# A change to a kernel

A Trainium2 kernel in raw Bass. Each change is traced through the code before it is run; then its result is given, and at the end why.

## The inputs

From the reference program:

~~~python
D_MODEL = 1024
BATCH = 1
SEQ = 512
DEPTH = 2
N_MEM = 256
HEAD_DIM = 64
ROPE_DIM = HEAD_DIM // 4
ROPE_THETA = 500000.0
RMS_EPS = 1e-6
N_TOK_HEADS = 12
N_MEM_HEADS = 4
MIX_WIDTH = (N_TOK_HEADS + N_MEM_HEADS) * HEAD_DIM
MEM_Q = N_MEM_HEADS * HEAD_DIM
D_FF = ((8 * D_MODEL // 3 + 255) // 256) * 256
Q_BLOCK = 128
DSA_KV_RANK = 128
DSA_NOPE = HEAD_DIM - ROPE_DIM
IDX_HEADS = 8
IDX_DIM = 64
DSA_TOPK_MAX = 256
DSA_COLS = [N_TOK_HEADS * HEAD_DIM, DSA_KV_RANK, ROPE_DIM,
            IDX_HEADS * IDX_DIM, IDX_DIM, IDX_HEADS, MEM_Q]
NSA_GROUPS = 2
NSA_HPG = N_TOK_HEADS // NSA_GROUPS
CMP_LEN = 32
CMP_STRIDE = 16
CMP_HIDDEN = 128
SLC_LEN = 64
SLC_TOP_MAX = 16
WIN = 512
NSA_Q_BLOCK = 64
FORCE_SCORE = 1e9
NSA_KV = NSA_GROUPS * HEAD_DIM
NSA_COLS = [N_TOK_HEADS * HEAD_DIM, NSA_KV, NSA_KV, NSA_KV, NSA_KV, NSA_KV, NSA_KV,
            N_TOK_HEADS * 3, MEM_Q]
N_A = (DEPTH + 1) // 2
N_B = DEPTH // 2
N_MIXERS = 2
N_GLA_LAYERS = (DEPTH + 1) // 2
def setup_inputs(seed=0):
    out = dict(first_inputs(seed))
    for name, value in second_inputs(seed + 1).items():
        if name != "x":
            out[name + "_2"] = value
    return out
def setup_inputs(seed=0):
    import zlib
    import numpy as np
    out = dict(_drawn_inputs(seed))
    spreads = {}
    factors = {'mem_norm': 8.0,
     'dsa_ckv_norm': 4.453,
     'nsa_cmp_pos_k': 64.0,
     'gla_b_gate_up_2': 8.0,
     'swa_sinks_2': 8.0,
     'ffn_norm': 3.913,
     'nsa_cmp_pos_v': 5.606,
     'nsa_cmp_k_w1': 4.038,
     'nsa_cmp_k_w2': 3.84}
    for name, (base, spread) in spreads.items():
        noise = np.random.default_rng([zlib.crc32(name.encode()), seed]).standard_normal(out[name].shape)
        drawn = base * np.exp(spread * noise) if base else spread * noise
        out[name] = __import__('jax').numpy.asarray(drawn.astype(out[name].dtype))
    for name, factor in factors.items():
        out[name] = (out[name] * factor).astype(out[name].dtype)
    return out
~~~

## The kernel

This version passes the check below. Parts that the changes do not touch are left out, as marked.

~~~python
from collections import namedtuple
from contextlib import ExitStack
import numpy as np
import concourse.bass as bass
from concourse import mybir
F32 = mybir.dt.float32
F32R = mybir.dt.float32r
BF16 = mybir.dt.bfloat16
I32 = mybir.dt.int32
ALU = mybir.AluOpType
ACT = mybir.ActivationFunctionType
AX = mybir.AxisListType
P = 128
SEQ, D, N_MEM, DEPTH = 512, 1024, 256, 2
KT = D // P
TT = SEQ // P
HD, ROPE = 64, 16
TOK_HEADS, MEM_HEADS = 12, 4
RANK, IDX_HEADS, IDX_DIM, TOPK = 128, 8, 64, 128
D_FF, D_FF2 = 2816, 4096
FT = D_FF // P
HALF_FT = D_FF2 // P // 2
N_CMP = (SEQ - 32) // 16 + 1
CMP_PAIRS = 16
GLA_HEADS, GLA_CHUNK = 4, 64
N_CHUNK = SEQ // GLA_CHUNK
# ... lines 27 to 31 left out
RING = 4
RAW = 2
AHEAD = RING - 1
GAINS = ["attn0", "attn1", "ffn0", "ffn1", "final", "mem0", "mem1", "mixpre0", "mixpre1", "mixpost0",
# ... lines 36 to 42 stand in the diff
GLA_QK = ["gk0", "gk1", "gq0", "gq1", "gk2", "gk3", "gq2", "gq3"]
def inverse_of(job):
# ... lines 45 to 79 left out
JOBS = plan()
OWN = {f"{prefix}.{j}": 2 + j % 4 for prefix in ("cat0", "cat1", "scat") for j in range(KT)}
OWN["sq0"] = 2
# ... lines 83 to 90 stand in the diff
    if _name not in OWN:
        JOB[_name] = len(JOB)
# ... lines 93 to 114 left out
FIRST = {
# ... lines 116 to 129 left out
def numbered(kind):
    groups, n = [], UNIT0[kind]
    for places in groups_of(kind):
        units, start = [], 0
        for head, qt, branch in places:
            end = start + P * len(key_tiles(kind, qt))
# ... lines 136 to 145 left out
SWA_START = [sum(P * len(key_tiles("swa", before)) for before in range(qt)) for qt in range(TT + 1)]
# ... lines 147 to 150 left out
def program(nc, A):
    with ExitStack() as ctx:
        def sb(name, shape, dt=F32, where=ctx):
            return where.enter_context(nc.sbuf_tensor(name, shape, dt))
        def sem(name):
            return ctx.enter_context(nc.semaphore(name))
# ... lines 157 to 164 left out
            k_dsa = [sb(f"k_dsa_{part}", [P, SEQ], F32R, s) for part in ("hi", "lo")]
# ... lines 166 to 192 left out
        with ExitStack() as s:
            q1 = sb("q1", [P, 6, SEQ], where=s)
            qmem1 = sb("qmem1", [P, 2, SEQ], where=s)
            k_nsa = [sb(f"k_nsa_{part}", [P, 4, SEQ], F32R, s) for part in ("hi", "lo")]
            v_nsa = sb("v_nsa", [P, TT, 4, HD + 1], where=s)
            gates = sb("gates", [P, TT, 3 * TOK_HEADS], where=s)
# ... lines 199 to 216 left out
            with ExitStack() as s2:
                cmp_w1 = [sb(f"cmp_w1{c}", [P, CMP_PAIRS, P], where=s2) for c in "kv"]
                cmp_x = [sb(f"cmp_x{c}", [P, CMP_PAIRS, 2, N_CMP], where=s2) for c in "kv"]
# ... lines 220 to 226 stand in the diff
            gla_hi = sb("gla_hi", [P, KT, SEQ], F32R, s)
            gsilu = sb("gsilu", [P, KT, SEQ], where=s)
            gla_mask = sb("gla_mask", [P, P], I32, s)
            k_inv = sb("k_inv", [P, 4, SEQ], where=s)
# ... lines 231 to 237 stand in the diff
                g_exp = sb("g_exp", [P, SEQ], where=s2)
                g_inv = sb("g_inv", [P, SEQ], where=s2)
                g_end = sb("g_end", [P, SEQ], where=s2)
                g_reset = sb("g_reset", [P, SEQ], where=s2)
            with ExitStack() as s2:
                k_endT = sb("k_endT", [P, 2, TT, P], where=s2)
                state = sb("state", [P, 2, N_CHUNK - 1, 2 * P], where=s2)
                attT = sb("attT", [P, 2, TT, P], where=s2)
# ... lines 246 to 250 left out
            k_swa = [sb(f"k_swa_{part}", [P, 2, SEQ], F32R, s) for part in ("hi", "lo")]
# ... lines 252 to 264 left out
        with ExitStack() as s:
            h_hi = sb("h_hi", [P, KT, SEQ], F32R, s)
            h_lo = sb("h_lo", [P, KT, SEQ], F32R, s)
# ... lines 268 to 274 left out
        diag = sb("diag", [P, SEQ])
        spare = sb("spare", [P, SEQ])
        w_raw = sb("w_raw", [P, RAW, KT * P])
        w_hi = sb("w_hi", [P, RING, KT * P], F32R)
        w_lo = sb("w_lo", [P, RING, KT * P], F32R)
        ident = sb("ident", [P, P])
# ... lines 281 to 297 left out
        oscale = sb("oscale", [P, 9])
# ... lines 299 to 304 stand in the diff
        relu_l, weighed, rope_t0 = sq, [sqacc, spare], tmp
        prob, probT = tmp, sq
        bank = [ctx.enter_context(nc.psum_tensor(f"bank{b}", [P, SEQ], F32)) for b in range(8)]
# ... lines 308 to 328 left out
        rstd_late = spare
        x_root_bank, gate_bank = bank[5], bank[2:5] + bank[6:7]
# ... lines 331 to 335 left out
        def by_chunk(t):
            return t.rearrange("p (n c) -> p n c", n=N_CHUNK)
# ... lines 338 to 353 left out
        raw_loaded = [sem(f"raw_loaded{b}") for b in range(RAW)]
        hi_ready, lo_ready = sem("hi_ready"), sem("lo_ready")
        chunks_used = sem("chunks_used")
        small_done = sem("small_done")
        evacuated = [sem(f"evacuated{b}") for b in range(2)]
# ... lines 359 to 364 left out
        late_sum, late_inverse, swa_biased = sem("late_sum"), sem("late_inverse"), sem("swa_biased")
# ... lines 366 to 372 stand in the diff
        x_added, x_summed, x_moved = sem("x_added"), sem("x_summed"), sem("x_moved")
# ... lines 374 to 395 left out
        g_absed, g_logged, g_cummed, g_exped, g_ended, g_gated = (sem("g_absed"), sem("g_logged"), sem("g_cummed"),
# ... lines 397 to 403 stand in the diff
        dve_step, act_step = sem("dve_step"), sem("act_step")
        mean_made = sem("mean_made")
        relu_done, stored = sem("relu_done"), sem("stored")
        def col(name, k=0):
            n = GAINS.index(name) * KT + k if name in GAINS else len(GAINS) * KT + EXTRA.index(name)
            return cols[:, n:n + 1]
        def wait_evacuated(eng, name, later=0):
            n = JOB[name]
            eng.wait_ge(evacuated[n % 2], n // 2 + 1 + later)
        def wait_product(eng, name, later=0):
            chunks = dict(JOBS)[name]
            if chunks:
                eng.wait_ge(chunks_used, CHUNK[name] + chunks + later)
            else:
                eng.wait_ge(small_done, SMALL[name] + 1)
        def of(name):
            return bank[OWN[name] if name in OWN else JOB[name] % 2]
# ... lines 421 to 489 left out
        def _(pool):
            def rest(t, per=0, i=0):
# ... lines 492 to 498 stand in the diff
                loops = (end - t) // RING
                if loops:
                    with pool.Fori(0, loops) as i:
                        for u in range(RING):
                            rest(t + u, RING, i)
                for t in range(t + loops * RING, end):
                    rest(t)
            def memory_queries_scaled(l, queries, rstd):
                for pair in range(2):
                    wait_evacuated(pool, f"qmem{l}.{pair}")
                    nc.gpsimd.tensor_tensor(queries[:, pair, :], queries[:, pair, :], rstd[:, :], ALU.mult).then_inc(mem_q_scaled, 1)
# ... lines 510 to 547 left out
            def norms(start, names):
                for name in names:
                    end = CHUNK[FIRST[name]] + AHEAD
# ... lines 551 to 579 left out
            end = CHUNK["wo0.0"] + AHEAD
# ... lines 581 to 587 left out
            end = CHUNK["wo1.0"] + AHEAD
# ... lines 589 to 599 left out
            end = CHUNK["mix1.0"] + AHEAD
# ... lines 601 to 613 left out
        def _(pe):
            def bank_free(n, per=0, i=0):
                if per or n >= 2:
                    pe.wait_ge(evacuated[n % 2], n // 2 + per // 2 * i)
            def chunk_ready(t, per=0, i=0):
                pe.wait_ge(lo_ready, t + 1 + per * i)
# ... lines 620 to 675 left out
            def slot(t, k, width=P):
                return (w_hi[:, t % RING, k * P:k * P + width], w_lo[:, t % RING, k * P:k * P + width])
            def column_tile(name, hs=(h_hi, h_lo), n=SEQ, last=True, norm=None, gla=False):
                t = CHUNK[name]
                bank_free(JOB[name])
                chunk_ready(t)
                for k in range(0 if norm else KT):
                    if gla:
                        pe.wait_ge(go_split, k + 1)
                    r = three(of(name)[:, 0:n], slot(t, k), (hs[0][:, k, :], hs[1][:, k, :]), k == 0, last and k == KT - 1)
                if norm:
                    r = after_norm(of(name)[:, 0:n], t, hs, norm)
                if last:
                    r.then_inc(chunks_used, 1)
            def first_column_tiles():
# ... lines 691 to 703 left out
                nc.tensor.matmul(of("kx")[:, :], slot(t, KT - 1)[0], h_lo[:, KT - 1, :], start=False, stop=True).then_inc(chunks_used, 1)
                t = CHUNK["qidx0"]
                pe.wait_ge(hi_ready, t + 1)
                for k in range(KT):
                    nc.tensor.matmul(of("qidx0")[:, :], slot(t, k)[0], h_hi[:, k, :], start=k == 0, stop=False)
                    nc.tensor.matmul(of("qidx0")[:, :], slot(t, k)[0], h_lo[:, k, :], start=False, stop=False)
# ... lines 710 to 715 stand in the diff
                assert t % RING < RING - 1
                bank_free(JOB[name])
                chunk_ready(t + 1)
# ... lines 719 to 724 left out
                r.then_inc(*((chunks_used, 2) if chunks else (small_done, 1)))
            def to_tokens(name, tile):
                job = f"{name}T"
                bank_free(JOB[job])
                if name != "widx":
                    wait_evacuated(pe, name)
                if name == "sv":
                    pe.wait_ge(swa_biased, 2)
                for a in range(TT):
                    r = nc.tensor.transpose(of(job)[:, a * P:(a + 1) * P], tile[:, a * P:(a + 1) * P], ident[:, :])
                r.then_inc(small_done, 1)
            def rounded(name, k):
                pe.wait_ge(gain_rounded, KT * GAINED.index(name) + k + 1)
            def normed(name, k):
# ... lines 739 to 806 left out
            def group_scores(unit):
                rows, l, pair = slice(HD * (unit.head % 2), HD * (unit.head % 2) + HD), int(unit.kind == "mem1"), unit.head // 2
                queries, out = slice(unit.qt * P, (unit.qt + 1) * P), score_bank[unit.n % 4]
# ... lines 810 to 825 left out
            def group_transposes(unit):
# ... lines 827 to 829 left out
                for n in range(len(key_tiles(unit.kind, unit.qt))):
                    part = slice(n * P, (n + 1) * P)
# ... lines 832 to 882 left out
            def compressed_transposes(p):
# ... lines 884 to 886 left out
                for hh in range(2):
                    part = slice(hh * P, (hh + 1) * P)
# ... lines 889 to 1051 left out
            def around(name, middle):
                t = CHUNK[name]
                bank_free(JOB[name])
                chunk_ready(t)
                for k in range(KT):
                    if k in middle:
                        middle[k]()
                    r = three(of(name)[:, :], slot(t, k), (h_hi[:, k, :], h_lo[:, k, :]), k == 0, k == KT - 1)
                r.then_inc(chunks_used, 1)
# ... lines 1061 to 1137 left out
            for l in range(DEPTH):
                if l == 1:
# ... lines 1140 to 1163 left out
                    nc.tensor.matmul(of("cmp_k")[:, 0:2 * N_CMP], cmp_w2k[:, :], cmp_hk[:, :], start=True, stop=True).then_inc(small_done, 1)
# ... lines 1165 to 1169 left out
                    r.then_inc(small_done, 1)
# ... lines 1171 to 1173 left out
                    column_tile("q1.5")
                    rope("q1.2")
                    token_tiles("vsw.a", 0, (0, 1))
# ... lines 1177 to 1186 stand in the diff
                    for p in range(2):
                        compressed_scores(p)
# ... lines 1189 to 1198 left out
                    def first_group_scores(half):
                        if half == 0:
                            pe.wait_ge(cmp_shifted, TOK_HEADS // 2)
                            pe.wait_ge(q_split, 24)
                        else:
                            pe.wait_ge(cmp_out, TOK_HEADS - 2)
# ... lines 1205 to 1207 left out
                    pe.wait_ge(cmp_moved, TOK_HEADS // 2)
                    pe.wait_ge(cmp_out, TOK_HEADS)
                    attention_by_groups(1)
                concat(l, f"cat{l}", f"mem{l}", UNIT0[f"mem{l}"] + 16, f"wo{l}.0", (cat_hi, cat_lo))
                for j in range(1, KT):
# ... lines 1213 to 1219 stand in the diff
                for a in range(TT):
# ... lines 1221 to 1225 left out
            for k in range(KT):
                if k == 6:
                    inverse_late("mixpre0")
                r = three(of("gk0")[:, :], slot(t, k), (h_hi[:, k, :], h_lo[:, k, :]), k == 0, k == KT - 1)
            r.then_inc(chunks_used, 1)
            column_tile("gk1")
            inverse_late("x")
# ... lines 1233 to 1239 stand in the diff
            around("gk2", {4: lambda: gate_logits(3)})
            for name in GLA_QK[5:]:
                column_tile(name)
# ... lines 1243 to 1245 left out
            def gla_keys(h):
                pe.wait_ge(g_gated, 3 * h + 3)
                name = f"gket{h}"
                bank_free(JOB[name])
                for a in range(TT):
# ... lines 1251 to 1309 stand in the diff
                    gla_turn(h)
            for l in range(DEPTH):
                if l == 1:
# ... lines 1313 to 1319 left out
                    r.then_inc(chunks_used, 1)
# ... lines 1321 to 1366 left out
        def _(act):
# ... lines 1368 to 1382 left out
            def move(name, out, src=None, func=ACT.Copy, **how):
                product(name)
                nc.scalar.activation(out, of(name)[:, 0:SEQ] if src is None else src, func, **how).then_inc(evacuated[JOB[name] % 2], 1)
# ... lines 1386 to 1393 left out
            def round_gained(name):
                b = AFTER_ADD.index(name)
                def rounded(k):
# ... lines 1397 to 1704 left out
            for l in range(DEPTH):
                if l == 1:
# ... lines 1707 to 1747 left out
                    def values(name, first):
# ... lines 1749 to 1764 left out
                    r.then_inc(evacuated[JOB["gatesT"] % 2], 1)
# ... lines 1766 to 1768 left out
                for j in range(KT):
                    split_ahead(CHUNK[f"wo{l}.{j}"])
                    wait_evacuated(act, f"wo{l}.{j}")
                    nc.scalar.activation(h_hi[:, j, :], x[:, j, :], ACT.Identity, scale=col(f"ffn{l}", j)).then_inc(gain_rounded, 1)
# ... lines 1773 to 1776 left out
            act.dma_start(w_gate[:, :], A["w_gate"]).then_inc(gla_in, 16)
            act.dma_start(gla_mask[:, :], A["gla_mask"]).then_inc(gla_in, 16)
            move("glr", glr[:, :])
# ... lines 1780 to 1786 stand in the diff
                nc.scalar.activation(g_ab[:, :], gate_bank[h][:, :], ACT.Abs, bias=col(f"gla_b{h}")).then_inc(g_absed, 1)
                act.wait_ge(g_absed, h + 1)
# ... lines 1789 to 1794 stand in the diff
                nc.scalar.activation(g_inv[:, :], g_cum[:, :], ACT.Exp, scale=-1.0 / GATE_NORM).then_inc(g_exped, 1)
                act.wait_ge(g_diffed, h + 1)
                nc.scalar.activation(g_end[:, :], g_end[:, :], ACT.Exp, scale=1.0 / GATE_NORM).then_inc(g_exped, 1)
            def gla_values(h, part):
                name, first = f"gv{h}.{part}", 2 * (part == "b")
                product(name)
                for n in range(2):
                    r = nc.scalar.activation(gv[:, first + n, 2 * h * P:(2 * h + 2) * P], of(name)[:, n * 2 * P:(n + 1) * 2 * P], ACT.Identity,
                                             scale=mean_sq[:, first + n:first + n + 1])
                r.then_inc(evacuated[JOB[name] % 2], 1)
            for name in GLA_QK:
# ... lines 1806 to 1820 stand in the diff
                if stage == "gate":
                    product(f"gg{h}")
                    wait_evacuated(act, f"gg{h}")
                    nc.scalar.activation(gsilu[:, h, :], gsilu[:, h, :], ACT.Silu).then_inc(g_silu, 1)
# ... lines 1825 to 1838 left out
                    nc.scalar.activation(root[:, 0:TT], psum_p[:, 0:TT], ACT.Sqrt, bias=eps[:, 0:1], scale=1.0 / (2 * P)).then_inc(go_rooted, 1)
# ... lines 1840 to 1846 stand in the diff
                    split_ahead(CHUNK["sk"])
# ... lines 1848 to 1899 left out
        def _(dve):
# ... lines 1901 to 1933 left out
            def rope(name, tables=(rope_c, rope_s)):
                raw, out, t = rope_tile(name)
# ... lines 1936 to 2004 left out
            def group_output(stream, k):
# ... lines 2006 to 2010 left out
                if kind == "nsa":
                    step_of = units[2].qt - qt
                    gate = gates[:, qt:units[2].qt + 1:step_of, 3 * head + 1:3 * head + 3]
# ... lines 2014 to 2056 left out
            def compressed_output(p):
# ... lines 2058 to 2061 left out
                for hh in range(2):
                    gate = gates[:, :, 3 * (2 * p + hh):3 * (2 * p + hh) + 1]
# ... lines 2064 to 2098 left out
            def concat(prefix, n):
                hi, lo = concat_of(n)
# ... lines 2101 to 2133 left out
            def up_relu(l, half):
                n0, t0 = JOB[f"mup{l}{half}.0"], CHUNK[f"mup{l}{half}.0"]
                c0, r0 = 2 * FT + HALF_FT * (2 * l + half), HALF_FT * (2 * l + half)
# ... lines 2137 to 2147 left out
            def down(prefix, per_tile, step_, name, dst, add):
# ... lines 2149 to 2152 left out
                def tiles(i, last=False):
                    for j in range(step_):
# ... lines 2155 to 2159 left out
                        if name in ("attn1", "final"):
# ... lines 2161 to 2163 left out
                            hi, lo = (part[:, bass.ds(step_ * i + j, 1), :].rearrange("p a n -> p (a n)") for part in (h_hi, h_lo))
# ... lines 2165 to 2247 left out
            def rest_of_rotated(j):
                dve.wait_ge(q_rounded, 2 * j + 2)
                for part, hi, lo in both_heads("dsa", j, of(f"q0.{j}")):
                    nc.vector.scalar_tensor_tensor(lo, part, SCALE, hi.bitcast(F32), ALU.mult, ALU.subtract).then_inc(q_split, 1)
# ... lines 2252 to 2264 left out
            attention_by_groups(0)
# ... lines 2266 to 2271 stand in the diff
                    def windows(name, c):
                        wait_evacuated(dve, name)
                        for g in range(2):
                            rows = slice(HD * g, HD * g + HD)
                            for half in range(2):
# ... lines 2277 to 2280 left out
                                nc.vector.tensor_tensor(out, win, pos, ALU.add).then_inc(cmp_built, 1)
# ... lines 2282 to 2317 left out
                for j in range(KT):
                    name = f"wo{l}.{j}"
                    wait_product(dve, name)
                    nc.vector.tensor_tensor(x[:, j, :], x[:, j, :], of(name)[:, :], ALU.add).then_inc(evacuated[JOB[name] % 2], 1)
# ... lines 2322 to 2327 left out
            dve.wait_ge(late_inverse, SPREAD.index("mixpre0") + 1)
# ... lines 2329 to 2337 stand in the diff
                dve.wait_ge(g_absed, h + 1)
                nc.vector.tensor_scalar(g_la[:, :], gate_bank[h][:, :], col(f"gla_b{h}"), 0.0, ALU.add, ALU.min).then_inc(g_cummed, 1)
# ... lines 2340 to 2346 stand in the diff
                nc.vector.tensor_tensor(g_la[:, :], g_la[:, :], g_ab[:, :], ALU.subtract).then_inc(g_cummed, 1)
                dve.wait_ge(g_cummed, 3 * h + 2)
                nc.vector.tensor_tensor_scan(g_cum[:, :], g_reset[:, :], g_la[:, :], 0.0, ALU.mult, ALU.add).then_inc(g_cummed, 1)
                dve.wait_ge(g_cummed, 3 * h + 3)
                cum = g_cum[:, :].rearrange("p (n c) -> p n c", c=GLA_CHUNK)
                last = cum[:, :, GLA_CHUNK - 1:GLA_CHUNK].to_broadcast([P, N_CHUNK, GLA_CHUNK])
                nc.vector.tensor_tensor(g_end[:, :].rearrange("p (n c) -> p n c", c=GLA_CHUNK), last, cum, ALU.subtract).then_inc(g_diffed, 1)
                dve.wait_ge(g_exped, 3 * h + 2)
                nc.vector.tensor_copy(decay[:, h, :], g_exp[:, :].rearrange("p (n c) -> p n c", c=GLA_CHUNK)[:, :, GLA_CHUNK - 1])
                nc.vector.scalar_tensor_tensor(queries, queries, float(P) ** -0.5, by_chunk(g_exp[:, :]), ALU.mult, ALU.mult).then_inc(g_gated, 1)
                nc.vector.tensor_tensor(k_inv[:, h, :], gk[:, h, :], g_inv[:, :], ALU.mult).then_inc(g_gated, 1)
# ... lines 2358 to 2360 left out
            for h in range(4):
                gla_gate(h)
                for k in (2 * h, 2 * h + 1):
                    nc.vector.scalar_tensor_tensor(x[:, k, :], x[:, k, :], col("final", k), x_root_bank[:, :], ALU.mult, ALU.mult).then_inc(x_normed, 1)
            dve.wait_ge(x_normed, KT)
            dve.wait_ge(gla_in, 32)
# ... lines 2367 to 2374 stand in the diff
                    dve.wait_ge(gds_ready, done + 1)
                    if n:
                        dve.wait_ge(state_made, done)
                        ins = nc.vector.scalar_tensor_tensor(state[:, h % 2, n, :], state[:, h % 2, n - 1, :], decay[:, h, n:n + 1], state_bank(n),
                                                             ALU.mult, ALU.add)
                    else:
                        ins = nc.vector.tensor_copy(state[:, h % 2, 0, :], state_bank(n))
                    ins.then_inc(state_made, 1)
            def gla_scale(h):
# ... lines 2384 to 2386 left out
                if h:
                    wait_product(dve, f"got{h - 1}.1")
                for j in range(2):
                    nc.vector.tensor_tensor(by_values(tmp[:, j, :]), by_values(go_bank[j][:, :]),
                                            inv_root[:, 2 * j:2 * j + 2].unsqueeze(2).to_broadcast([P, 2, 2 * P]), ALU.mult).then_inc(go_scaled, 1)
            def gla_norm(h):
                for j in range(2):
# ... lines 2394 to 2401 stand in the diff
                nc.vector.tensor_tensor(gsilu[:, h, :], of(name)[:, :], rstd_late[:, :], ALU.mult).then_inc(evacuated[JOB[name] % 2], 1)
            def gla_split(h):
                for j in range(2):
                    k = 2 * h + j
                    dve.wait_ge(go_rounded, k + 1)
                    nc.vector.tensor_tensor(gla_lo[:, k, :], gsilu[:, k, :], gla_hi[:, k, :].bitcast(F32), ALU.subtract).then_inc(go_split, 1)
# ... lines 2408 to 2420 left out
            for l in range(DEPTH):
                if l == 1:
# ... lines 2423 to 2445 left out
                    last = KT - 1
# ... lines 2447 to 2539 left out
def by_columns(w):
    k, n = w.shape
    pad = -n % P
    if pad:
        w = np.concatenate([w, np.zeros((k, pad), w.dtype)], 1)
    n = (n + pad) // P
    return w.reshape(k // P, P, n, P).transpose(2, 1, 0, 3).reshape(n, P, k)
def by_rows_of(w, per_tile):
    f, n = w.shape
    pad = per_tile * D - f
    if pad:
        w = np.concatenate([w, np.zeros((pad, n), w.dtype)], 0)
    return w.reshape(per_tile, KT, P, n // P, P).transpose(3, 0, 2, 1, 4).reshape(-1, P, D)
def interleave(a, b):
# ... lines 2554 to 2559 stand in the diff
    q, ckv, k_rope, q_idx, k_idx, w_idx, q_mem = np.split(w, np.cumsum([768, 128, 16, 512, 64, 8]).tolist(), 1)
    gap = np.zeros((D, HD - ROPE), w.dtype)
    kx = np.concatenate([k_idx, k_rope, gap[:, 0:16], w_idx, gap[:, 0:24]], 1)
    mem_k, mem_v = ([w[:, half * 2 * P:(half + 1) * 2 * P] for w in v["mem_w_kv"]] for half in range(2))
    out += [by_columns(a) for a in (kx, q_idx, ckv, mem_k[0][:, 0:P], q_mem[:, 0:P], mem_k[0][:, P:], mem_v[0], mem_k[1],
                                      mem_v[1], q, q_mem[:, P:])]
    for l in range(DEPTH):
        if l == 1:
            w = v["nsa_w_in"][0]
# ... lines 2569 to 2575 stand in the diff
        out.append(by_rows_of(v["ffn_w_down"][l], 3))
# ... lines 2577 to 2583 stand in the diff
            q, k, vv = np.split(w, [1024, 1152], 1)
            out += [by_columns(a) for a in (k, vv, q)]
        out.append(by_columns(v["gla_w_out_2"][0] if l == 0 else v["swa_w_out_2"][0]))
# ... lines 2587 to 2611 left out
def lay_out(v):
# ... lines 2613 to 2618 left out
    columns = [vec[n].reshape(KT, P).T for n in GAINS] + [f["dsa_ckv_norm"][0][:, None], f["gla_b_gate_up_2"][0].reshape(4, P).T,
# ... lines 2620 to 2623 left out
    out = {
# ... lines 2625 to 2630 left out
        "sinks": np.broadcast_to(f["swa_sinks_2"][0][None, :], (P, 16)),
        "cmp_w1": np.stack([pairs(f["nsa_cmp_k_w1"][0]), pairs(f["nsa_cmp_v_w1"][0])]),
# ... lines 2633 to 2639 stand in the diff
def build(nc, arrays):
    A = {n[3:]: nc.dram_tensor(n, a.shape, mybir.dt.from_np(a.dtype), kind="ExternalInput").ap() for n, a in arrays.items()}
# ... lines 2642 to 2651 left out
~~~

## The check

Each version is built for the chip and then run in the instruction-level simulator with its race detector on. The run must end, and the outputs must be finite and agree with the reference within bounds. A version can fail by a data race, a semaphore race, a deadlock, NaN or inf, wrong values, a read of memory that it has not written, or a refusal by the build. The simulator fills memory that was never written with NaN and refuses most reads of bytes that still belong to an earlier tile. The race detector takes semaphore waits and drains, with what follows from them, as order. Queue order serves between TensorE's matmuls and transposes, except in the row-tile case below; on another engine it does not order a compute instruction's write after an earlier compute instruction's read, whatever the distance. It also counts as data races, when nothing orders them, two engines on one PSUM bank and 32-partition quadrant, reads included; two matmuls from different row tiles of one tiling mode into one bank and quadrant; and two Pool instructions in which different Q7 cores both read or both write the same 16 partitions, the cores being counted from each operand's start partition. A wait on an engine's compute instruction covers its earlier compute instructions. Most reads of SBUF or PSUM bytes last written under another tensor's name are refused, padding included.

## Change 1, to the kernel above

~~~diff
--- before.py
+++ after.py
@@ -36,7 +36,7 @@
          "mixpost1", "mlppre0", "mlppre1", "mlppost0", "mlppost1", "swa_b_out", "swa_b_q"]
 EXTRA = ["ckv", "gla_b0", "gla_b1", "gla_b2", "gla_b3", "gla_n0", "gla_n1", "swa_bk", "swa_bv"]
 N_COLS = len(GAINS) * KT + len(EXTRA)
-GLA_STAGES = [("gate", 0), ("keys", 0), ("gate", 1), ("states", 0), ("keys", 1), ("gate", 2), ("outputs", 0), ("states", 1), ("keys", 2),
+GLA_STAGES = [("keys", 0), ("gate", 0), ("gate", 1), ("states", 0), ("keys", 1), ("gate", 2), ("outputs", 0), ("states", 1), ("keys", 2),
               ("scale", 0), ("gate", 3), ("turn", 0), ("outputs", 1), ("states", 2), ("keys", 3), ("scale", 1), ("gate", 4), ("turn", 1),
               ("outputs", 2), ("scale", 2), ("states", 3), ("gate", 5), ("turn", 2), ("outputs", 3), ("split", 0), ("scale", 3), ("gate", 6),
               ("split", 1), ("gate", 7), ("turn", 3), ("split", 2), ("split", 3)]
@@ -83,8 +83,10 @@
 OWN["sq1"] = 3
 OWN.update({f"sum.mlppre{l}": 3 for l in range(DEPTH)})
 OWN.update({f"inv.{name}": 2 for name in ("mixpost0", "mlppost0", "mixpost1")})
+OWN.update({f"got{h}.1": 5 for h in range(4)}, gatt0=5)
 OWN.update({f"q0.{j}": 2 + j for j in range(6)}, dsa_k=2, dsa_v=3)
 JOB, CHUNK, SMALL = {}, {}, {}
+NARROW = {"gates": 3 * TOK_HEADS, "glr": 16}
 _chunks = _small = 0
 for _name, _c in JOBS:
     CHUNK[_name], SMALL[_name] = _chunks, _small
@@ -220,7 +222,7 @@
             q_nsa = sb("q_nsa", [P, TOK_HEADS, SEQ], F32R, s)
             rstd_nsa = sb("rstd_nsa", [P, SEQ], where=s)
         with ExitStack() as s:
-            gq = sb("gq", [P, 4, N_CHUNK, 2, GLA_CHUNK], where=s)
+            gq = sb("gq", [P, 4, N_CHUNK, GLA_CHUNK], where=s)
             gk = sb("gk", [P, 4, SEQ], where=s)
             with ExitStack() as s2:
                 gv = sb("gv", [P, TT, D], where=s2)
@@ -231,7 +233,7 @@
             decay = sb("decay", [P, 4, N_CHUNK], where=s)
             with ExitStack() as s2:
                 glr = sb("glr", [P, SEQ], where=s2)
-                w_gate = sb("w_gate", [16, 4 * P], where=s2)
+                w_gate = sb("w_gate", [HD + 16, 4 * P], where=s2)
                 g_ab = sb("g_ab", [P, SEQ], where=s2)
                 g_la = sb("g_la", [P, SEQ], where=s2)
                 g_cum = sb("g_cum", [P, SEQ], where=s2)
@@ -299,6 +301,7 @@
         mean_sq = sb("mean_sq", [P, TT])
         both_gains = sb("both_gains", [P, KT])
         eps_out = sb("eps_out", [P, TT])
+        both_halves = sb("both_halves", [P, NARROW["gates"]])
         root, inv_root = rinv[:, 0:TT], oscale[:, 0:TT]
         def gains_at(name, k):
             return cols[:, bass.ds(GAINS.index(name) * KT + k, 1)]
@@ -366,7 +369,7 @@
         act_made, act_rounded, act_ready = sem("act_made"), sem("act_rounded"), sem("act_ready")
         gate_normed, silu_done, up_normed = sem("gate_normed"), sem("silu_done"), sem("up_normed")
         gain_made = sem("gain_made")
-        eps_made = sem("eps_made")
+        eps_made, halves_made = sem("eps_made"), sem("halves_made")
         gain_rounded, gain_split = sem("gain_rounded"), [sem("gain_split_even"), sem("gain_split_odd")]
         gained_sq_done, gained_sq_added = sem("gained_sq_done"), sem("gained_sq_added")
         x_normed, m_scaled = sem("x_normed"), sem("m_scaled")
@@ -397,7 +400,8 @@
                                                                   sem("g_exped"), sem("g_ended"), sem("g_gated"))
         gz_ready, k_normed, g_silu = sem("gz_ready"), sem("k_normed"), sem("g_silu")
         go_ready, go_squared, go_rooted, go_inverted = sem("go_ready"), sem("go_squared"), sem("go_rooted"), sem("go_inverted")
-        go_scaled, gq_padded = sem("go_scaled"), sem("gq_padded")
+        go_scaled, got_normed = sem("go_scaled"), sem("got_normed")
+        first_local = sem("first_local")
         g_diffed, gds_ready, state_made = sem("g_diffed"), sem("gds_ready"), sem("state_made")
         go_rounded, go_split = sem("go_rounded"), sem("go_split")
         std_ready = sem("std_ready")
@@ -492,7 +496,16 @@
                 pool.wait_ge(hi_ready, t + 1 + per * i)
                 nc.gpsimd.tensor_tensor(w_lo[:, t % RING, :], w_raw[:, t % RAW, :],
                                         w_hi[:, t % RING, :].bitcast(F32), ALU.subtract).then_inc(lo_ready, 1)
+            def narrow_rest(t, columns):
+                pool.wait_ge(hi_ready, t + 1)
+                raw, hi = (part.rearrange("p (k n) -> p k n", k=KT)[:, :, HD:HD + columns] for part in (w_raw[:, t % RAW, :], w_hi[:, t % RING, :]))
+                nc.gpsimd.tensor_tensor(hi, raw, hi.bitcast(F32), ALU.subtract).then_inc(lo_ready, 1)
             def rests(t, end):
+                for name, columns in NARROW.items():
+                    if t <= CHUNK[name] < end:
+                        rests(t, CHUNK[name])
+                        narrow_rest(CHUNK[name], columns)
+                        t = CHUNK[name] + 1
                 while t < end and t % RING:
                     rest(t)
                     t += 1
@@ -710,6 +723,16 @@
                 chunk_ready(t)
                 for k in range(KT):
                     r = nc.tensor.matmul(of("qidx0")[:, :], slot(t, k)[1], h_hi[:, k, :], start=False, stop=k == KT - 1)
+                r.then_inc(chunks_used, 1)
+            def narrow_tile(name, norm=None):
+                t, out = CHUNK[name], of(name)[:, :]
+                bank_free(JOB[name])
+                chunk_ready(t)
+                for part in range(2):
+                    for k in range(KT):
+                        if norm:
+                            (normed if part else rounded)(norm, k)
+                        r = nc.tensor.matmul(out, slot(t, k)[0], (h_hi, h_lo)[part][:, k, :], start=part + k == 0, stop=part == 1 and k == KT - 1)
                 r.then_inc(chunks_used, 1)
             def token_tiles(name, chunks, tiles, hs=(h_hi, h_lo)):
                 t = CHUNK[name]
@@ -1177,10 +1200,16 @@
                     rope("q1.3")
                     token_tiles("vsw.b", 2, (2, 3))
                     rope("q1.4")
-                    column_tile("gates")
+                    narrow_tile("gates")
                     rope("q1.5")
                     column_tile("qmem1.0")
-                    to_tokens("gates", diag)
+                    bank_free(JOB["gatesT"])
+                    wait_evacuated(pe, "gates")
+                    pe.wait_ge(halves_made, 1)
+                    for a in range(TT):
+                        r = nc.tensor.matmul(of("gatesT")[:, a * P:a * P + NARROW["gates"]], diag[:, a * P:(a + 1) * P], both_halves[:, :],
+                                             start=True, stop=True)
+                    r.then_inc(small_done, 1)
                     for name in ("cmp_k", "cmp_v"):
                         wait_evacuated(pe, name)
                     pe.wait_ge(roped, len(ROPES))
@@ -1213,7 +1242,7 @@
                     column_tile(f"wo{l}.{j}", (cat_hi, cat_lo))
                 up_late(f"up{l}", 2 * FT, f"ffn{l}")
                 down(f"down{l}", act_hi, act_lo, FT, 3, 4, FT * l)
-            column_tile("glr", norm="mixpre0")
+            narrow_tile("glr", "mixpre0")
             pe.wait_ge(sq_added, 9 * (SUMS.index("final") + 1))
             pe.wait_ge(gained_sq_added, KT + 2)
             for n, src in enumerate((sqacc, spare)):
@@ -1233,7 +1262,7 @@
             pe.wait_ge(gla_in, 32)
             pe.wait_ge(k_normed, 1)
             def gate_logits(h):
-                nc.tensor.matmul(gate_bank[h][:, :], w_gate[:, h * P:(h + 1) * P], glr[0:16, :], start=True, stop=True).then_inc(gz_ready, 1)
+                nc.tensor.matmul(gate_bank[h][:, :], w_gate[:, h * P:(h + 1) * P], glr[0:HD + 16, :], start=True, stop=True).then_inc(gz_ready, 1)
             gate_logits(0)
             around("gq0", {4: lambda: gate_logits(1)})
             around("gq1", {4: lambda: gate_logits(2)})
@@ -1251,59 +1280,74 @@
                     r = nc.tensor.transpose(of(name)[:, a * P:(a + 1) * P], gk[:, h, a * P:(a + 1) * P], ident[:, :])
                 r.then_inc(small_done, 1)
                 name = f"gatt{h}"
-                bank_free(JOB[name])
+                if h:
+                    bank_free(JOB[name])
                 for a in range(TT):
-                    r = nc.tensor.matmul(of(name)[:, a * P:(a + 1) * P], k_inv[:, h, a * P:(a + 1) * P], gq[:, h, 2 * a:2 * a + 2, 0, :],
+                    r = nc.tensor.matmul(of(name)[:, a * P:(a + 1) * P], k_inv[:, h, a * P:(a + 1) * P], gq[:, h, 2 * a:2 * a + 2, :],
                                          start=True, stop=True)
                 r.then_inc(small_done, 1)
-            def gla_states(h):
+            def gla_states(h, chunks):
                 wait_evacuated(pe, f"gket{h}")
                 wait_evacuated(pe, f"gv{h}.a")
                 wait_evacuated(pe, f"gv{h}.b")
                 last = N_CHUNK - 1
                 if h:
                     pe.wait_ge(state_made, last * h)
-                for n in range(last):
+                for n in chunks:
                     o = GLA_CHUNK * (n % 2)
                     if n >= 4:
                         pe.wait_ge(state_made, last * h + n - 3)
+                    if n == 3 and h >= 2:
+                        pe.wait_ge(got_normed, h - 1)
+                    if n == 3 and h == 0:
+                        pe.wait_ge(first_local, 1)
                     nc.tensor.matmul(state_bank(n), k_endT[o:o + GLA_CHUNK, h % 2, n // 2, :],
                                      gv[o:o + GLA_CHUNK, n // 2, h * 2 * P:(h + 1) * 2 * P], start=True, stop=True).then_inc(gds_ready, 1)
             def gla_outputs(h):
-                wait_evacuated(pe, f"gatt{h}")
+                if h:
+                    wait_evacuated(pe, f"gatt{h}")
+                else:
+                    pe.wait_ge(first_local, 1)
                 pe.wait_ge(state_made, (N_CHUNK - 1) * (h + 1))
                 values = slice(h * 2 * P, (h + 1) * 2 * P)
-                pe.wait_ge(gq_padded, 1)
                 for j in range(2):
                     if h:
                         pe.wait_ge(go_scaled, 2 * (h - 1) + j + 1)
                     for a in (2 * j, 2 * j + 1):
                         out = go_bank[j][:, a % 2 * 2 * P:(a % 2 + 1) * 2 * P]
-                        nc.tensor.matmul(out, attT[:, h % 2, a, :], gv[:, a, values], start=True, stop=False)
+                        halves = [slice(0, GLA_CHUNK), slice(GLA_CHUNK, P)]
+                        for tokens in halves:
+                            nc.tensor.matmul(out[tokens, :], attT[:, h % 2, a, tokens], gv[:, a, values], start=True, stop=not a and not tokens.start)
                         for n in (2 * a, 2 * a + 1):
                             if n:
-                                c0 = (2 * n - n % 2) * GLA_CHUNK
-                                only = gq[:, h, :, :, :].rearrange("p n z c -> p (n z c)")[:, c0:c0 + P]
-                                r = nc.tensor.matmul(out, only, state[:, h % 2, n - 1, :], start=False, stop=n % 2 == 1)
+                                tokens = halves[n % 2]
+                                r = nc.tensor.matmul(out[tokens, :], gq[:, h, n, :], state[:, h % 2, n - 1, :], start=False, stop=True)
                     r.then_inc(go_ready, 1)
             def gla_turn(h):
                 pe.wait_ge(go_scaled, 2 * h + 2)
                 for j in range(2):
                     name = f"got{h}.{j}"
-                    bank_free(JOB[name])
+                    if j:
+                        pe.wait_ge(state_made, (N_CHUNK - 1) * min(h + 1, 3) + 4)
+                        if h:
+                            pe.wait_ge(got_normed, h)
+                    else:
+                        bank_free(JOB[name])
                     for a in range(TT):
                         c0 = a % 2 * 2 * P + j * P
                         r = nc.tensor.transpose(of(name)[:, a * P:(a + 1) * P], tmp[:, a // 2, c0:c0 + P], ident[:, :])
                     r.then_inc(small_done, 1)
             for stage, h in GLA_STAGES:
                 if stage == "gate" and h == 5:
-                    around("gg5", {4: lambda: gla_states(3)})
+                    around("gg5", {2: lambda: gla_states(3, range(4)), 6: lambda: gla_states(3, range(4, N_CHUNK - 1))})
                 elif stage == "gate":
                     column_tile(f"gg{h}")
                 elif stage == "keys":
                     gla_keys(h)
+                    if h:
+                        gla_states(h - 1, range(4, N_CHUNK - 1))
                 elif stage == "states" and h < 3:
-                    gla_states(h)
+                    gla_states(h, range(4))
                 elif stage == "outputs":
                     gla_outputs(h)
                 elif stage == "turn":
@@ -1780,7 +1824,7 @@
             split_ahead(CHUNK["gk0"])
             act.wait_ge(mean_made, 1)
             nc.scalar.activation(rinv[:, 0:2 * TT], oscale[:, 0:2 * TT], ACT.Sqrt, bias=eps[:, 0:1]).then_inc(root_ready, 1)
-            def gate_exponentials(h):
+            def gate_exponentials(h, between=None):
                 act.wait_ge(gz_ready, h + 1)
                 if h:
                     act.wait_ge(g_cummed, 3 * h)
@@ -1789,6 +1833,8 @@
                 nc.scalar.activation(g_ab[:, :], g_ab[:, :], ACT.Exp, scale=-1.0).then_inc(act_step, 1)
                 act.wait_ge(act_step, 4 + h)
                 nc.scalar.activation(g_ab[:, :], g_ab[:, :], ACT.Ln, bias=1.0).then_inc(g_logged, 1)
+                if between:
+                    between()
                 act.wait_ge(g_cummed, 3 * h + 3)
                 act.wait_ge(g_gated, 3 * h)
                 nc.scalar.activation(g_exp[:, :], g_cum[:, :], ACT.Exp, scale=1.0 / GATE_NORM).then_inc(g_exped, 1)
@@ -1806,15 +1852,16 @@
                 if name[1] == "k":
                     move(name, gk[:, int(name[2]), :])
                 else:
-                    move(name, gq[:, int(name[2]), :, 0, :], by_chunk(of(name)[:, :]))
+                    move(name, gq[:, int(name[2]), :, :], by_chunk(of(name)[:, :]))
                 if name in ("gq0", "gk2", "gq2"):
                     gate_exponentials(("gq0", "gk2", "gq2").index(name))
             act.wait_ge(inverse_ready, INVERSES.index("inv.mixpre0") + 1)
             gla_values(0, "a")
             gla_values(0, "b")
             split_ahead(CHUNK["gv1.b"])
-            gate_exponentials(3)
-            for h in range(1, 4):
+            gate_exponentials(3, lambda: gla_values(1, "a"))
+            gla_values(1, "b")
+            for h in range(2, 4):
                 for part in "ab":
                     gla_values(h, part)
             for stage, h in GLA_STAGES:
@@ -1840,7 +1887,10 @@
                 elif stage == "split":
                     act.wait_ge(go_ready, 8)
                     for j in range(2):
-                        wait_evacuated(act, f"got{h}.{j}")
+                        if j:
+                            act.wait_ge(got_normed, h + 1)
+                        else:
+                            wait_evacuated(act, f"got{h}.0")
                         nc.scalar.activation(gla_hi[:, 2 * h + j, :], gsilu[:, 2 * h + j, :], ACT.Copy).then_inc(go_rounded, 1)
             for l in range(DEPTH):
                 if l == 1:
@@ -2266,6 +2316,7 @@
             for l in range(DEPTH):
                 if l == 1:
                     inverse_late("attn1", rstd_nsa)
+                    nc.vector.tensor_tensor(both_halves[:, :], ident[:, 0:NARROW["gates"]], ident[:, HD:HD + NARROW["gates"]], ALU.add).then_inc(halves_made, 1)
                     def compressed_input(name, c):
                         wait_product(dve, name)
                         nc.vector.tensor_tensor(tmp[:, c, :], of(name)[:, :], rstd_nsa[:, :], ALU.mult).then_inc(evacuated[JOB[name] % 2], 1)
@@ -2329,9 +2380,8 @@
             step(nc.vector.tensor_copy(rstd_late[:, :], late_inverse_bank[:, :]))
             dve.sem_inc(inverse_ready, 1)
             wait_evacuated(dve, "glr")
-            nc.vector.tensor_tensor(glr[0:16, :], glr[0:16, :], rstd_late[0:16, :], ALU.mult).then_inc(k_normed, 1)
+            nc.vector.tensor_tensor(glr[0:HD + 16, :], glr[0:HD + 16, :], rstd_late[0:HD + 16, :], ALU.mult).then_inc(k_normed, 1)
             step(nc.vector.memset(attT[:, :, :, :], 0.0))
-            nc.vector.memset(gq[:, :, :, 1, :].rearrange("p h n c -> p (h n) c"), 0.0).then_inc(gq_padded, 1)
             step(nc.vector.memset(g_reset[:, :], 1.0))
             step(nc.vector.memset(g_reset[:, :].rearrange("p (n c) -> p n c", c=GLA_CHUNK)[:, :, 0:1], 0.0))
             def gla_gate(h):
@@ -2340,7 +2390,7 @@
                 wait_evacuated(dve, f"gk{h}")
                 step(nc.vector.tensor_tensor(gk[:, h, :], gk[:, h, :], rstd_late[:, :], ALU.mult))
                 wait_evacuated(dve, f"gq{h}")
-                queries = gq[:, h, :, 0, :]
+                queries = gq[:, h, :, :]
                 step(nc.vector.tensor_tensor(queries, queries, by_chunk(rstd_late[:, :]), ALU.mult))
                 dve.wait_ge(g_cummed, 3 * h + 1)
                 dve.wait_ge(g_logged, h + 1)
@@ -2367,8 +2417,9 @@
             def gla_scores(h):
                 name = f"gatt{h}"
                 wait_product(dve, name)
-                nc.vector.copy_predicated(attT[:, h % 2, :, :], gla_mask[:, :].unsqueeze(1).to_broadcast([P, TT, P]),
-                                          of(name)[:, :].rearrange("p (a n) -> p a n", a=TT)).then_inc(evacuated[JOB[name] % 2], 1)
+                kept = nc.vector.copy_predicated(attT[:, h % 2, :, :], gla_mask[:, :].unsqueeze(1).to_broadcast([P, TT, P]),
+                                                 of(name)[:, :].rearrange("p (a n) -> p a n", a=TT))
+                kept.then_inc(evacuated[JOB[name] % 2] if h else first_local, 1)
             def gla_states(h):
                 for n in range(N_CHUNK - 1):
                     done = (N_CHUNK - 1) * h + n
@@ -2394,8 +2445,9 @@
                     name = f"got{h}.{j}"
                     wait_product(dve, name)
                     dve.wait_ge(g_silu, 2 * h + j + 1)
-                    nc.vector.scalar_tensor_tensor(gsilu[:, 2 * h + j, :], of(name)[:, :], col(f"gla_n{j}"), gsilu[:, 2 * h + j, :],
-                                                   ALU.mult, ALU.mult).then_inc(evacuated[JOB[name] % 2], 1)
+                    normed = nc.vector.scalar_tensor_tensor(gsilu[:, 2 * h + j, :], of(name)[:, :], col(f"gla_n{j}"), gsilu[:, 2 * h + j, :],
+                                                            ALU.mult, ALU.mult)
+                    normed.then_inc(got_normed if j else evacuated[JOB[name] % 2], 1)
             def gate_normed_by_root(h):
                 name = f"gg{h}"
                 wait_product(dve, name)
@@ -2554,6 +2606,8 @@
     return np.stack([a, b], 1).reshape(-1, *a.shape[1:])
 def twice(w):
     return np.concatenate([w, w], 1)
+def beside(w):
+    return np.concatenate([w, np.zeros((w.shape[0], HD - w.shape[1]), w.dtype), w], 1)
 def weight_stream(v):
     out = []
     w = v["dsa_w_in"][0]
@@ -2569,7 +2623,7 @@
             q, kc, vc, ks, vs, kw, vw, gates, q_mem = np.split(w, np.cumsum([768] + [128] * 6 + [36]).tolist(), 1)
             for a in (ks, kc, vc, kw):
                 out.append(by_columns(a))
-            out += [by_columns(a) for a in (q, vs, vw, gates, q_mem)]
+            out += [by_columns(a) for a in (q, vs, vw, beside(gates), q_mem)]
         out.append(by_columns(v["w_o"][l]))
         gate, upw = np.split(v["ffn_w_in"][l], 2, 1)
         out.append(interleave(by_columns(gate), by_columns(upw)))
@@ -2577,7 +2631,7 @@
     w = v["gla_w_in_2"][0]
     q, k, vv, g, glr = np.split(w, np.cumsum([512, 512, 1024, 1024]).tolist(), 1)
     qk = {f"g{n}{h}": a[:, h * P:(h + 1) * P] for n, a in (("q", q), ("k", k)) for h in range(GLA_HEADS)}
-    out += [by_columns(a) for a in [glr] + [qk[name] for name in GLA_QK] + [vv, g]]
+    out += [by_columns(a) for a in [beside(glr)] + [qk[name] for name in GLA_QK] + [vv, g]]
     for l in range(DEPTH):
         if l == 1:
             w = v["swa_w_in_2"][0]
@@ -2633,7 +2687,7 @@
         "cmp_pos": np.stack([np.tile(f[f"nsa_cmp_pos_{c}"][0].reshape(CMP_PAIRS, 2, HD).transpose(2, 1, 0), (2, 1, 1)) for c in "kv"]),
         "cmp_w2k": twice(f["nsa_cmp_k_w2"][0]),
         "cmp_w2v": f["nsa_cmp_v_w2"][0],
-        "w_gate": f["gla_w_gate_up_2"][0],
+        "w_gate": beside(f["gla_w_gate_up_2"][0].T).T,
     }
     out.update(shape_constants())
     return {"in_" + n: np.ascontiguousarray(a) for n, a in out.items()}
~~~

### Trace

1. The diff in order.
- GLA_STAGES: keys 0 now comes before gate 0.
- OWN: `got{h}.1` and `gatt0` go to bank 5, out of the bank 0/1 rotation. NARROW is new.
- `gq` loses its zero halves, and w_gate grows to 80 rows. both_halves, halves_made, got_normed and first_local are new; gq_padded goes.
- Pool: `narrow_rest` writes the low part into w_hi columns 64 and up.
- PE: `narrow_tile` for gates and glr, gatesT by matmul, gate_logits over 80 rows. gatt0 has no bank_free, states are split 0..3 and 4..6, outputs go by 64-token halves, and turn has new waits.
- ACT: `between` in gate_exponentials, gv order, split waits.
- DVE: both_halves, glr over 80 rows, padding memset gone, scores and norm signal new semaphores.
- Host: `beside` for gates, glr and w_gate.

2. Narrow chunk. Per k, columns 0..n-1 and 64..64+n-1 both hold w. ACT rounds into w_hi. Pool waits `hi_ready, t + 1` and overwrites w_hi at HD:HD+columns with raw minus hi. PE waits on lo_ready t+1, then multiplies by h_hi and by h_lo. Output rows 0.. hold hi·h and rows 64.. hold lo·h; their sum is the product. `start=part + k == 0` starts once, and the stop is the last matmul. Is lo_ready still one per chunk? `rests` splits at the narrow chunk and narrow_rest increments once. Reuse of the slot follows chunks_used. The values hold.

3. gatesT. both_halves[p, c] = ident[p, c] + ident[p, c+64], with c < 36 and columns up to 100, is [128, 36]. diag rows 0..35 and 64..99 are summed per token, and PE waits on halves_made 1. Each of the 4 matmuls writes a different 128-column range of one bank with start=True and no accumulation. Correct.

4. glr. Is any row among 0..79 unwritten? The move writes all 128 rows. Rows 16..63 come from zero columns, giving 0. w_gate is `beside(w.T).T`, shape [80, 512], with zeros in the middle, and arrives by DMA under gla_in. DVE scales rows 0..79 before k_normed 1, which PE waits on. Closed.

5. Outputs by halves. For a=0, tokens 0..63: start, stop=True, since n=0 has no state term. Tokens 64..127: start, then n=1 adds with start=False. For a=1, start=True clears the bank's bits on its quadrants, but a=0's additions were issued already, so nothing later accumulates there. The Trainium skill states that groups in different quadrants of a bank are independent, so the two 64-row halves do not clear each other. gq[:, h, n, :] is [128, 64] and its output is 64 rows. For a=3, n=6 and 7 use states 5 and 6. The removed gq_padded wait guarded only bytes that no longer exist.

6. Could the split states deadlock? PE order: keys0, gg0, gg1, states0 n=0..3, keys1, then states0 n=4..6. DVE sits in states 0 until keys1 gets past its bank_free calls. Ordinary jobs are gket0, gg0, gg1, gket1, gatt1. gket1 needs gg0 evacuated and gatt1 needs gg1 evacuated, both DVE work before states 0. For h=1: gket2 needs gatt1, gatt2 needs gg2, both earlier on DVE. turn0's `got0.1` needs state_made 7+4=11, which states 1 gives after keys2. turn1 needs 18, turn2 25. For turn3, min(4,3)=3 also gives 25. states2 n=3 needs got_normed 1, from turn0; states3 n=3 needs 2, from turn1. No cycle appears on the printed lines.

7. gv order on ACT. gla_values(1,"a") now comes between Ln and the g_cummed 12 wait. It needs PE's gv1.a product, which depends on gv0.a being evacuated, and that came earlier. PE does not need gate 3's exponentials first, so this progresses.

8. Bank 5 tenants. `x_root_bank, gate_bank = bank[5], bank[2:5] + bank[6:7]`. Now `of("gatt0")` is bank[5] as well. Readers of x_root_bank: DVE's loop `for h in range(4): gla_gate(h)`, then x[:, k] for k = 2h and 2h+1, reading `x_root_bank[:, :]` and incrementing x_normed. The last reads, k=6 and 7, come after gla_gate(3). Does PE wait for them before gatt0?

9. PE's gla_keys(0) is now the first stage. Its waits: `g_gated, 3`, met by gla_gate(0) before even k=0 is read; bank_free of gket0; then transposes; then, because of `if h:`, no wait; then four matmuls with start=True into bank 5. bank_free(gket0) reaches the evacuation of the job two earlier, a gv tile moved by ACT after gate_exponentials(3).

10. What does that ACT work carry from DVE? gate_exponentials(3) waits g_cummed 12, g_gated 9 and g_diffed 4. g_diffed 4 is raised inside gla_gate(3), so it covers x_normed for k=0..5. It does not cover k=6 and 7, which DVE issues after decay, queries, k_inv and the key product. The later gv evacuations add no wait on DVE.

11. Is there another path? The old order had gg0 first and bank_free on gatt0. DVE evacuates gg0 only after `dve.wait_ge(x_normed, KT)`. Now gg0 comes after gatt0, and bank_free is dropped. In states 0, n=3 waits on first_local, which lies after gatt0 and cannot protect it. Lines 1243-1245 before gla_keys are left out; three lines fit the eight gv token tiles that must be issued there. No printed PE wait names x_normed. chunk_ready leads to Pool and ACT, neither of which shows a later DVE dependence.

12. Consequence: PE writes gatt0 on bank 5, all quadrants, while DVE may still read bank 5 for k=6 or 7. The Trainium skill says TensorE writing and VectorE reading one bank and quadrant together is a collision; semaphores must guard by bank. Even with favourable timing, the detector asks for an ordering, and none is printed. Overwritten roots would also spoil x.

13. Remaining: `got{h}.1` in bank 5 waits for the next head's state 3 and for got_normed h. For h=0, gatt0's reader precedes state work. ACT's split waits on got_normed h+1 for the odd tile. These close.

14. Forecast: the unordered access of bank 5, gatt0 against the last two x_root_bank reads, is the only fault found and comes before the GLA stages proceed. It would be reported as a data race. The doubt left is an unseen PE wait in lines 1243-1245.

Verdict before the run: it fails with a data race (chance of passing: 24 in 100).

### Result

The version failed with a data race.

~~~text
PsumBankConflict: PSUM bank conflict (core 0): PE WRITE(bank5) and the earlier DVE READ(bank5) both use PSUM bank 5, partitions 0-31, and nothing orders them: the earlier instruction is DVE instruction #1153 and engine PE is only synchronized with DVE instructions through #1147.
Prior Instruction I-16061 : DVE TensorScalarPtr out=[dt.float32@x_set+3584:[[4096, 128], [1, 512]]] in=[dt.float32@x_set+3584:[[4096, 128], [1, 512]], dt.float32@cols_set+39:[[145, 128], [1, 1]], dt.float32@bank5_set:[[512, 128], [1, 512]]] op0=AluOpType.mult reverse0=False op1=AluOpType.mult reverse1=False apply_transpose=False is_tensor_scalar_addr=False is_scalar_tensor_tensor=True is_tensor_tensor_scan=False negate_second_output=False  update:S[x_normed]++1
Current Instruction I-6842 :  PE Matmult out=[dt.float32@bank5_set:[[512, 128], [1, 128]]] in=[dt.float32@gq_set:[[2048, 128], [1, 128]], dt.float32@k_inv_set:[[2048, 128], [1, 128]]] start_tensor_calc=True stop_tensor_calc=True tile_size=(128, 128) tile_position=(0, 0) 
~~~

## Trying a fix

Steps 8 to 12 found this fault. I-16061 (DVE #1153) is the x_normed multiply reading bank5; I-6842 is gatt0's matmul on k_inv and gq. PE is synchronized only through #1147. The `h == 0` branch must wait for all KT increments.

~~~diff
--- before.py
+++ after.py
@@ -1283,4 +1283,6 @@
                 if h:
                     bank_free(JOB[name])
+                else:
+                    pe.wait_ge(x_normed, KT)
                 for a in range(TT):
                     r = nc.tensor.matmul(of(name)[:, a * P:(a + 1) * P], k_inv[:, h, a * P:(a + 1) * P], gq[:, h, 2 * a:2 * a + 2, :],
~~~

The wait covers every DVE read of bank 5 as x_root_bank before the first gatt0 matmul. DVE itself waits for the same count, so KT is reached, and the PE products that the multiplies need precede the GLA stages. Later writes to bank 5 follow through first_local, state_made and got_normed. The doubts are an unseen dependence in omitted lines and a second fault in the many other parts of the change. Chance of passing: 85 in 100.

The patched version passed the check.

The run confirms that eight `x_normed` increments order the last read of `x_root_bank` before `gatt0`, with no deadlock and no second fault; the patched version was not run on a chip. The wait cures the fault, since each increment sits on a read itself. It gives up the overlap of those multiplies with `gatt0` and with the TensorE work queued behind it, such as the `gg0` product, and keeps the rest of the change.

## Why change 1 failed

The Trainium skill's PSUM page gives the rule that decides the case: TensorE writing and VectorE reading one bank and quadrant at once raises `PSUM_COLLISION`, and the reader mostly gets wrong data. A chip would be harmed whenever the two overlap (not run).

Before the change `gatt0` was not in bank 5, so its matmuls could not meet the `x_root_bank` reads. It also came after gate 0 and had its own `bank_free`.

The trace in hindsight. The forecast before the run was right, and by the true cause. Steps 8 to 12 decided it and hold.

False, all beside the fault:
- Step 3, "writes a different 128-column range": each matmul writes 36 columns, starting at a·128.
- Step 6, "which states 1 gives after keys2": PE issues head 1's n = 0..3 at `("states", 1)`, before `("keys", 2)`, and these give 7+4 = 11.
- Step 13, "waits for the next head's state 3": at h = 3, `min(h + 1, 3)` keeps head 3 itself.

Steps 9 and 11 rested in part on left-out lines about the gv jobs. The first result settles the doubt in step 14: no hidden PE wait covers k = 7. The patched version bears out step 13's reading that the later uses of bank 5 close.

To carry over. When a product moves into another PSUM bank, or its stage moves earlier or loses its bank wait, check that the matmul engine waits, directly or through other waits, for the last access by another engine to that bank in the quadrants written. A wait that covers only an earlier instruction of the reading engine is not enough.
